# A change to a kernel

A Trainium2 kernel in raw Bass. Each change is traced through the code before it is run; then its result is given, and at the end why.

## The inputs

From the reference program:

~~~python
D_MODEL = 1024
BATCH = 1
SEQ = 512
DEPTH = 1
CHUNK = 64
Q_BLOCK = 128
N_HEADS = 8
HEAD_DIM = 64
ATTN_WIDTH = N_HEADS * 2 * HEAD_DIM
POOL_WINDOWS = (2, 4, 8, 16)
POOL_GROUP = 128
N_POOL_GROUPS = len(POOL_WINDOWS)
POOL_WIDTH = N_POOL_GROUPS * POOL_GROUP
IN_WIDTH = 3 * ATTN_WIDTH + POOL_WIDTH
N_BRANCHES = 2
N_BUCKETS = 32
MAX_DISTANCE = 128
MEM_LEN = 256
X_HEADS = 4
X_HEAD_DIM = D_MODEL // X_HEADS
N_EXPERTS = 32
TOP_K = 4
D_FF = D_MODEL
SWIGLU_ALPHA = 1.702
SWIGLU_LIMIT = 7.0
MOE_BLOCK = 128
EPS = 1e-6
kernel_name = "hybrid_diffattn_pool_moe_chunk_causal"
_drawn_inputs = setup_inputs
def setup_inputs(seed: int = 0) -> dict:
    key = jax.random.key(seed)
    ks = iter(jax.random.split(key, 40))
    L = DEPTH
    f32 = jnp.float32
    def nrm(shape, scale):
        return jax.random.normal(next(ks), shape, f32) * scale
    def gain(shape):
        return 1.0 + nrm(shape, 0.05)
    return {
        "x": nrm((BATCH, SEQ, D_MODEL), 1.0),
        "mem": nrm((BATCH, MEM_LEN, D_MODEL), 1.0),
        "norm_mix_g": gain((L, D_MODEL)),
        "w_in": nrm((L, D_MODEL, IN_WIDTH), D_MODEL ** -0.5),
        "lambda_q1": nrm((L, HEAD_DIM), 0.1),
        "lambda_k1": nrm((L, HEAD_DIM), 0.1),
        "lambda_q2": nrm((L, HEAD_DIM), 0.1),
        "lambda_k2": nrm((L, HEAD_DIM), 0.1),
        "rel_bias": nrm((N_BUCKETS, N_HEADS), 0.5),
        "subln_g": gain((L, 2 * HEAD_DIM)),
        "w_attn_up": nrm((L, ATTN_WIDTH, D_MODEL), ATTN_WIDTH ** -0.5),
        "pool_mix": nrm((L, N_POOL_GROUPS, POOL_GROUP, POOL_GROUP), POOL_GROUP ** -0.5),
        "pool_scale": 1.0 + nrm((L, POOL_WIDTH), 0.1),
        "w_pool_up": nrm((L, POOL_WIDTH, D_MODEL), POOL_WIDTH ** -0.5),
        "w_gate": nrm((L, D_MODEL, N_BRANCHES * D_MODEL), D_MODEL ** -0.5),
        "b_gate": nrm((L, N_BRANCHES * D_MODEL), 0.1),
        "w_out": nrm((L, D_MODEL, D_MODEL), D_MODEL ** -0.5),
        "norm_x_g": gain((L, D_MODEL)),
        "norm_mem_g": gain((L, D_MODEL)),
        "w_xq": nrm((L, D_MODEL, D_MODEL), D_MODEL ** -0.5),
        "w_xkv": nrm((L, D_MODEL, 2 * D_MODEL), D_MODEL ** -0.5),
        "w_xo": nrm((L, D_MODEL, D_MODEL), D_MODEL ** -0.5),
        "norm_ffn_g": gain((L, D_MODEL)),
        "w_router": nrm((L, D_MODEL, N_EXPERTS), D_MODEL ** -0.5),
        "b_router": nrm((L, N_EXPERTS), 0.01),
        "w_gu": nrm((L, N_EXPERTS, D_MODEL, 2 * D_FF), D_MODEL ** -0.5),
        "b_gu": nrm((L, N_EXPERTS, 2 * D_FF), 0.01),
        "w_down": nrm((L, N_EXPERTS, D_FF, D_MODEL), D_FF ** -0.5),
        "b_down": nrm((L, N_EXPERTS, D_MODEL), 0.01),
        "final_norm_g": gain((D_MODEL,)),
    }
def setup_inputs(seed=0):
    import zlib
    import numpy as np
    out = dict(_drawn_inputs(seed))
    spreads = {}
    factors = {'norm_x_g': 4.396, 'b_gu': 8.0, 'b_down': 8.0}
    for name, (base, spread) in spreads.items():
        noise = np.random.default_rng([zlib.crc32(name.encode()), seed]).standard_normal(out[name].shape)
        drawn = base * np.exp(spread * noise) if base else spread * noise
        out[name] = __import__('jax').numpy.asarray(drawn.astype(out[name].dtype))
    for name, factor in factors.items():
        out[name] = (out[name] * factor).astype(out[name].dtype)
    return out
~~~

## The kernel

This version passes the check below. Parts that the changes do not touch are left out, as marked.

~~~python
import math
from contextlib import ExitStack
import concourse.bass as bass
from concourse import mybir
from concourse.alu_op_type import AluOpType as ALU
F32 = mybir.dt.float32
F32R = mybir.dt.float32r
BF16 = mybir.dt.bfloat16
I32 = mybir.dt.int32
U32 = mybir.dt.uint32
ACT = mybir.ActivationFunctionType
AX = mybir.AxisListType
P = 128
D = 1024
KT = D // P
T = 512
TT = T // P
HEADS = 8
HD = 64
WINDOWS = (2, 4, 8, 16)
PAD = 16
CHUNK = 64
MEM = 256
# ... lines 24 to 26 left out
CAP = 96
EXTRA = T * TOPK // CAP
BLOCKS = E + EXTRA + 1
EPS = 1e-6
LAM_INIT = 0.8 - 0.6 * math.exp(0.0)
RELW = 640
NEG = -1e30
LIMIT = 7.0
ALPHA = 1.702
RING = 4
RAWS = 6
FIRST = 3
QTS = (0, 3, 1, 2)
# ... lines 40 to 48 stand in the diff
class Chunk:
    def __init__(self, name, c, index, first_unit, units, emptier, order):
        self.name, self.c, self.index = name, c, index
        self.first_unit, self.units = first_unit, units
        self.end_unit = first_unit + units
        self.emptier = emptier
# ... lines 55 to 61 stand in the diff
            chunks.append(Chunk(name, c, len(chunks), unit, units, emptier, emptied[emptier]))
            unit += units
            emptied[emptier] += 1
    return chunks, unit
# ... lines 66 to 71 stand in the diff
    n = abs(rel)
    large = min(8 + sum(n * n >= 64 * 2 ** j for j in range(1, 9)), 15)
    return (16 if rel > 0 else 0) + (n if n < 8 else large)
# ... lines 75 to 84 left out
def vec_column(name):
    at = 0
    for n, rows in VEC_ROWS:
        if n == name:
            return at
        at += rows
    raise KeyError(name)
def build(nc, A, out):
    with ExitStack() as ctx:
        def at(name, kb, shape, dt=F32):
            return nc.alloc_sbuf_tensor_at(name, shape, dt, offset=SB0 + int(kb * KB))
        small_at = [204 * KB]
        def small(name, shape, dt=F32):
            size = 4 if dt != BF16 else 2
            for n in shape[1:]:
                size *= n
            here = small_at[0]
            small_at[0] += (size + 31) // 32 * 32
            assert SB0 + small_at[0] <= 229344, name
            return nc.alloc_sbuf_tensor_at(name, shape, dt, offset=SB0 + here)
        def sem(name):
            return ctx.enter_context(nc.semaphore(name))
# ... lines 107 to 109 left out
        whi = at("whi", 32, [P, RING, UW], F32R)
        wlo = at("wlo", 64, [P, RING, UW], F32R)
        hThi = at("hThi", 96, [P, KT, T], F32R)
        hTlo = at("hTlo", 112, [P, KT, T], F32R)
# ... lines 114 to 121 left out
        hfT = at("hfT", 112, [P, KT, T])
        x_raw = at("x_raw", 128, [P, TT, D])
# ... lines 124 to 130 stand in the diff
        X = at("X", 160, [P, TT, D])
        kxT = at("kxT", 128, [P, KT, MEM])
# ... lines 133 to 137 left out
        relbias = at("relbias", 184, [P, 2, T])
        zexp = at("zexp", 188, [P, 2, 2, T])
        wts = at("wts", 196, [P, 2, T])
        wtsT = at("wtsT", 200, [P, 2, 4, P])
# ... lines 142 to 172 left out
        ident = small("ident", [P, P])
        ones = small("ones", [P, P], BF16)
        lower = small("lower", [P, P], BF16)
        vecT = small("vecT", [P, 53])
# ... lines 177 to 186 stand in the diff
        def later(name, shape, dt=F32):
            size = 4 if dt != BF16 else 2
# ... lines 189 to 238 left out
        relrow = at("relrow", 147, [P, E, HEADS])
        first16 = at("first16", 198.5, [P, 4, PAD])
        poolw = at("poolw", 200, [P, 4, P])
        ps = ctx.enter_context(nc.psum_tensor("ps", [P, 8, 512], F32))
# ... lines 243 to 247 left out
        hi_done, lo_done, unit_used = sem("hi_done"), sem("lo_done"), sem("unit_used")
        act_emptied, dve_emptied = sem("act_emptied"), sem("dve_emptied")
        x_in = [sem(f"x_in{t}") for t in range(TT)]
        vecs_in, lam_in, rel_in, first_in, poolw_in, mem_in, x_again, wr_in = (
            sem(n) for n in ("vecs_in", "lam_in", "rel_in", "first_in", "poolw_in", "mem_in", "x_again", "wr_in"))
        gains_in, braw_in = sem("gains_in"), sem("braw_in")
        const_step, const_ready = sem("const_step"), sem("const_ready")
        chain = sem("chain")
        vec_ps, vec_ready = sem("vec_ps"), sem("vec_ready")
        sq_done, norm_ready, turned, turn_hi, turn_lo = (
            sem(n) for n in ("sq_done", "norm_ready", "turned", "turn_hi", "turn_lo"))
        lam_dots, lam_exp = sem("lam_dots"), sem("lam_exp")
        biasrep_ready, biasrep_out = sem("biasrep_ready"), sem("biasrep_out")
        bias_in, bias_masked = sem("bias_in"), sem("bias_masked")
        pool_ready, pool_ps, mix_ready, mix_hi, mix_lo = (
            sem(n) for n in ("pool_ready", "pool_ps", "mix_ready", "mix_hi", "mix_lo"))
# ... lines 264 to 270 stand in the diff
        bias3_ready, hf_ready, hf_stored, hfT_ps, hfT_ready = (
            sem(n) for n in ("bias3_ready", "hf_ready", "hf_stored", "hfT_ps", "hfT_ready"))
        rl_ps, top_sub, top_exp, chosen_ready, rank_ps, count_ps, dest_ready, ctl_ready = (
            sem(n) for n in ("rl_ps", "top_sub", "top_exp", "chosen_ready", "rank_ps", "count_ps", "dest_ready",
                             "ctl_ready"))
        table_zeroed, table_filled, table_in = sem("table_zeroed"), sem("table_filled"), sem("table_in")
        late_const = sem("late_const")
        out_first, xo_first = sem("out_first"), sem("xo_first")
        rlT_ps, rlT_ready = sem("rlT_ps"), sem("rlT_ready")
        first_sel_ready, first_ps, first_ready = sem("first_sel_ready"), sem("first_ps"), sem("first_ready")
        zeros_ready = sem("zeros_ready")
# ... lines 282 to 286 left out
        glu_ready, gu_read, sig_ready, t_ready, hid_ready, a_turned, a_hi, a_ready = (
            sem(n) for n in ("glu_ready", "gu_read", "sig_ready", "t_ready", "hid_ready", "a_turned",
                             "a_hi", "a_ready"))
        rows_zeroed, ycur_ready, gate_ready = sem("rows_zeroed"), sem("ycur_ready"), sem("gate_ready")
        y_copied, y_added, moe_done = sem("y_copied"), sem("y_added"), sem("moe_done")
        part_in = [sem(f"part_in{t}") for t in range(TT)]
        fin_sq, fin_ready, out_stored = sem("fin_sq"), sem("fin_ready"), sem("out_stored")
# ... lines 294 to 296 left out
        W = {"q": (A["w_in"][0], 0), "k": (A["w_in"][0], D), "v": (A["w_in"][0], 2 * D), "u": (A["w_in"][0], 3 * D),
             "g0": (A["w_gate"][0], 0), "ya": (A["w_attn_up"][0], 0), "g1": (A["w_gate"][0], D),
             "yb": (A["w_pool_up"][0], 0), "xk": (A["w_xkv"][0], 0), "xv": (A["w_xkv"][0], D),
# ... lines 300 to 306 stand in the diff
            dense_loads = DENSE_UNITS // RING if m % RAWS < RING else 0
            return 16 * (dense_loads + m // RAWS + 1)
        @block.sync
        def _(sp):
# ... lines 311 to 313 left out
            def dense_unit(u):
                ch, half = UNITS[u]
                w, col = W[ch.name]
# ... lines 317 to 319 left out
                dst = raw[:, u % RING, :].rearrange("p (k n) -> p k n", k=4)
# ... lines 321 to 365 left out
        def _(pool):
# ... lines 367 to 369 left out
            pool.wait_ge(const_step, 2)
# ... lines 371 to 374 left out
            pool.dma_start(relrow[:, :, :].rearrange("p b h -> p (b h)"), A["rel_bias"].rearrange(
                "(a b) h -> a (b h)", a=1).broadcast_to([P, E * HEADS])).then_inc(rel_in, 16)
            for n, name in enumerate(("lambda_q1", "lambda_k1", "lambda_q2", "lambda_k2")):
                pool.dma_start(lamrow[:, n, :], A[name][0:1, :].broadcast_to([P, HD])).then_inc(lam_in, 16)
            pool.dma_start(first16[:, :, :].rearrange("p g t -> p (g t)"), A["first_means"].broadcast_to([P, 4 * PAD])
                           ).then_inc(first_in, 16)
# ... lines 381 to 386 stand in the diff
            pool.wait_ge(biasrep_ready, len(BUCKET_RUNS))
# ... lines 388 to 400 stand in the diff
            pool.wait_ge(mix_hi, 4)
            for t in range(MEM // P):
                pool.dma_start(mem_raw[:, t, :], A["mem"][0, t * P:(t + 1) * P, :]).then_inc(mem_in, 16)
            pool.wait_ge(unit_used, OF["xv"][-1].end_unit)
# ... lines 405 to 410 left out
            pool.dma_start(gain_ffn[:, :], A["norm_ffn_g"][0:1, :].broadcast_to([P, D])).then_inc(gains_in, 16)
# ... lines 412 to 427 left out
                   allow_small_or_imprecise_dtypes=True).then_inc(late_const, 1)
            g.iota(iota_s[:, :], [[1, CAP]], base=0, channel_multiplier=0,
# ... lines 430 to 439 stand in the diff
            def gather(block_column, copied, turned_before):
                pool.wait_ge(table_in, 16)
# ... lines 442 to 445 left out
                pool.wait_ge(idx_copied, copied)
                g.indirect_dma_start(out=xg[:, :], out_offset=None, in_=hf_rows,
# ... lines 448 to 454 stand in the diff
            def add_rows(block_column, ready, before=None):
                if before is not None:
# ... lines 457 to 463 left out
                g.indirect_dma_start(out=moe_rows, out_offset=bass.IndirectOffsetOnAxis(ap=ycur[:, 0:1], axis=0),
                                     in_=ybuf[:, :], in_offset=None, compute_op=ALU.add).then_inc(y_added, 16)
# ... lines 466 to 523 left out
        def _(act):
            s = nc.scalar
            prepared = [0]
            def prep(u):
                act.wait_ge(raw_landed[u % RING], landed(u))
                if u >= RING:
                    act.wait_ge(unit_used, u - RING + 1)
                s.activation(whi[:, u % RING, :], raw[:, u % RING, :], ACT.Copy).then_inc(hi_done, 1)
            def prep_to(end):
                while prepared[0] < min(end, DENSE_UNITS + RING):
                    prep(prepared[0])
                    prepared[0] += 1
# ... lines 536 to 545 left out
            def read_chunk(ch, tile, last=4, extra=None, held_back=0):
                act.wait_ge(unit_used, ch.end_unit)
                if extra:
                    act.wait_ge(*extra)
                for i in range(last):
                    ins = tile(i, ps[:, ch.bank + i, :])
                ins.then_inc(act_emptied, 1)
                prep_to(ch.end_unit + RING - held_back)
# ... lines 554 to 557 left out
            for t in range(TT):
# ... lines 559 to 561 left out
                s.activation(junk0[:, :], x_raw[:, t, :], ACT.Square, accum_out=stat[:, NORM_X, t:t + 1]
                             ).then_inc(sq_done, 1)
            prep_to(2)
            act.wait_ge(vec_ready, 1)
            turn_evac(0, OF["u"][0].bank, hThi, vec_column("norm_mix_g"))
# ... lines 567 to 587 stand in the diff
                    kb = QTS[st % TT] + 1
# ... lines 589 to 607 stand in the diff
            act.dma_start(moe_rows[T:, :], zeros[0:CAP, :]).then_inc(rows_zeroed, 16)
# ... lines 609 to 619 stand in the diff
            act.wait_ge(mem_in, 16 * (MEM // P))
            act.wait_ge(rows_zeroed, 16 * (TT + 2))
            squares(NORM_MEM, range(MEM // P), lambda t: mem_raw[:, t, :], junk_mem[:, :])
            def gate1_evac(ch):
                read_chunk(ch, lambda i, b: s.activation(
                    gate1[:, 4 * ch.c + i, :], b, ACT.Sigmoid,
                    bias=vecT[:, bg + 8 + 4 * ch.c + i:bg + 8 + 4 * ch.c + i + 1]))
            gate1_evac(OF["g1"][0])
            mg = vec_column("norm_mem_g")
            for k in range(KT):
                act.wait_ge(turned, KT + k // 2 * 2 + 2)
                s.activation(mThi[:, k, :], ps[:, OF["mt"][0].bank + k // 2, k % 2 * MEM:(k % 2 + 1) * MEM], ACT.Copy,
                             scale=vecT[:, mg + k:mg + k + 1]).then_inc(turn_hi, 1)
# ... lines 633 to 755 left out
        def _(dve):
# ... lines 757 to 759 left out
            def link(ins):
                links[0] += 1
                ins.then_inc(chain, 1)
                dve.wait_ge(chain, links[0])
            def prep_to(end):
                while prepared[0] < min(end, DENSE_UNITS + RING):
                    u = prepared[0]
                    dve.wait_ge(hi_done, u + 1)
                    v_.tensor_tensor(wlo[:, u % RING, :], raw[:, u % RING, :], whi[:, u % RING, :].bitcast(F32),
                                     ALU.subtract).then_inc(lo_done, 1)
                    prepared[0] += 1
            def rstd(sums, width):
                n = sums.shape[-1]
                y, t = newton[:, 0, 0:n], newton[:, 1, 0:n]
                link(v_.tensor_scalar(sums, sums, 1.0 / width, EPS, ALU.mult, ALU.add))
                link(v_.tensor_scalar(y.bitcast(I32), sums.bitcast(I32), -0.5, float(0x5F3759DF), ALU.mult, ALU.add))
                for step in range(3):
                    link(v_.scalar_tensor_tensor(out=t, in0=y, scalar=-0.5, in1=y, op0=ALU.mult, op1=ALU.mult))
                    link(v_.tensor_tensor(t, t, sums, ALU.mult))
                    link(v_.scalar_tensor_tensor(out=sums if step == 2 else y, in0=t, scalar=1.5, in1=y, op0=ALU.add,
                                                 op1=ALU.mult))
            def norm(which, tiles, dst, src):
                dve.wait_ge(sq_done, SQ_BEFORE[which] + tiles[-1] + 1)
                rstd(stat[:, which, tiles[0]:tiles[-1] + 1], D)
                for t in tiles:
                    v_.tensor_scalar(dst(t), src(t), stat[:, which, t:t + 1], None, ALU.mult).then_inc(norm_ready, 1)
            def turn_evac(turn, base, hi, lo, gcol, ks=range(KT)):
                for k in ks:
                    dve.wait_ge(turn_hi, KT * turn + k + 1)
                    v_.scalar_tensor_tensor(out=lo[:, k, :], in0=ps[:, (base + k) % 8, :], scalar=vecT[:, gcol + k:gcol + k + 1],
                                            in1=hi[:, k, :].bitcast(F32), op0=ALU.mult, op1=ALU.subtract
                                            ).then_inc(turn_lo, 1)
# ... lines 792 to 798 stand in the diff
            prep_to(2)
            turn_evac(0, OF["u"][0].bank, hThi, hTlo, vec_column("norm_mix_g"), range(KT // 2, KT))
# ... lines 801 to 815 left out
            for g, w in enumerate(WINDOWS):
# ... lines 817 to 831 left out
                link(v_.scalar_tensor_tensor(out=mixT[:, g, :], in0=padded[cur][:, PAD:], scalar=1.0 / w,
                                             in1=padded[0][:, PAD:], op0=ALU.mult, op1=ALU.subtract))
                link(v_.tensor_tensor(tmp[:, PAD:2 * PAD], padded[cur][:, PAD:2 * PAD], first16[:, g, :], ALU.mult))
# ... lines 835 to 841 stand in the diff
                v_.tensor_scalar(mixT[:, g, :], ps[:, OF["pm"][0].bank + g, :], vecT[:, pcol + g:pcol + g + 1], None,
# ... lines 843 to 894 stand in the diff
                    ins = v_.tensor_tensor(c, ps[:, ch.bank + i, :], c, ALU.mult)
                ins.then_inc(dve_emptied, 1)
                prep_to(ch.end_unit + RING)
            dve.wait_ge(dve_emptied, OF["ya"][-1].emptied)
# ... lines 899 to 1125 left out
            for t in range(0, TT, 2):
                dve.wait_ge(sq_done, 3 * TT + 2 + t + 2)
                rstd(stat[:, NORM_OUT, t:t + 2], D)
                for tt in (t, t + 1):
                    v_.scalar_tensor_tensor(out=fin[:, tt, :], in0=X[:, tt, :],
                                            scalar=stat[:, NORM_OUT, tt:tt + 1], in1=gain_out[:, :],
                                            op0=ALU.mult, op1=ALU.mult).then_inc(fin_ready, 1)
        @block.tensor
        def _(pe):
            t_ = nc.tensor
            def split_product(dst, first, second, start, stop):
                t_.matmul(dst, first[0], second[0], start=start, stop=False)
# ... lines 1138 to 1144 stand in the diff
                free_banks(ch)
                kts = 4 * ch.units
                for half in range(ch.units):
                    u = ch.first_unit + half
                    if ready:
                        pe.wait_ge(ready[0], ready[1][half])
                    pe.wait_ge(lo_done, u + 1)
                    for kk in range(4):
                        k = 4 * half + kk
                        for i in range(tiles):
                            if feature_major:
                                col = kk * 512 + i * P
                                first = (whi[:, u % RING, col:col + P], wlo[:, u % RING, col:col + P])
                                second = (act_hi[:, k, 0:n], act_lo[:, k, 0:n])
                                dst = ps[:, ch.bank + i, 0:n]
                            else:
                                first = (act_hi[:, k, i * P:(i + 1) * P], act_lo[:, k, i * P:(i + 1) * P])
                                second = (whi[:, u % RING, kk * 512:kk * 512 + 512],
                                          wlo[:, u % RING, kk * 512:kk * 512 + 512])
                                dst = ps[:, ch.bank + i, :]
                            mm = split_product(dst, first, second, k == 0, k == kts - 1)
                    mm.then_inc(unit_used, 1)
            def dense_by_tokens(chunks, act_hi, act_lo, first_done):
                for half, ch in enumerate(chunks):
                    free_banks(ch)
                    for c in range(2):
                        for j in range(2):
# ... lines 1172 to 1174 left out
                            for kk in range(4):
                                k = 4 * j + kk
                                for i in range(2):
                                    tok_ = slice((2 * half + i) * P, (2 * half + i + 1) * P)
                                    mm = split_product(
# ... lines 1180 to 1186 left out
            def turn(base, src, ready, before, done, second=None):
                for pair in range(2):
                    for k0 in (0, KT // 2):
                        if pair == 0 and k0 and second is not None:
                            pe.wait_ge(*second)
                        for t in (2 * pair, 2 * pair + 1):
                            pe.wait_ge(ready, before + t + 1)
                            for k in range(k0, k0 + KT // 2):
                                tr = t_.transpose(ps[:, (base + k) % 8, t * P:(t + 1) * P],
                                                  src[t][:, k * P:(k + 1) * P], ident[:, :])
                                if t == TT - 1:
                                    tr.then_inc(done, 1)
            pe.wait_ge(const_ready, 2)
            pe.wait_ge(vecs_in, 16 * len(VEC_ROWS))
            t_.transpose(ps[:, 6, 0:53], vecs[:, :], ident[0:53, 0:53]).then_inc(vec_ps, 1)
            pe.wait_ge(vec_ready, 1)
            turn(OF["u"][0].bank, [x_raw[:, t, :] for t in range(TT)], norm_ready, 0, turned)
# ... lines 1204 to 1265 stand in the diff
            for t in range(MEM // P):
                pe.wait_ge(norm_ready, TT + t + 1)
                for k in range(KT):
                    tr = t_.transpose(ps[:, mt.bank + k // 2, k % 2 * MEM + t * P:k % 2 * MEM + (t + 1) * P],
                                      mem_raw[:, t, k * P:(k + 1) * P], ident[:, :])
                    if t == MEM // P - 1:
                        tr.then_inc(turned, 1)
# ... lines 1273 to 1287 left out
            def cross_logits(st):
                h, qt = st // TT, st % TT
# ... lines 1290 to 1325 left out
            ROUTER, TURNED = OF["xo"][0].bank, OF["xo"][0].bank + 1
# ... lines 1327 to 1443 left out
~~~

## The check

Each version is built for the chip and then run in the instruction-level simulator with its race detector on. The run must end, and the outputs must be finite and agree with the reference within bounds. A version can fail by a data race, a semaphore race, a deadlock, NaN or inf, wrong values, a read of memory that it has not written, or a refusal by the build. The simulator fills memory that was never written with NaN and refuses most reads of bytes that still belong to an earlier tile.

## Change 1, to the kernel above

~~~diff
--- before.py
+++ after.py
@@ -40,9 +40,10 @@
 UW = 2048
 KB = 1024
 SB0 = 16512
-GROUPS = [("u", 1, 2, "dve"), ("q", 2, 2, "act"), ("k", 2, 2, "act"), ("v", 2, 2, "act"),
+GROUPS = [("u", 1, 2, "dve"), ("q", 1, 2, "act"), ("k", 1, 2, "act"), ("v", 1, 2, "act"),
           ("pm", 1, 0, "dve"),
-          ("g0", 2, 2, "act"), ("ya", 2, 2, "dve"), ("g1", 1, 2, "act"), ("mt", 1, 0, "dve"),
+          ("q", 1, 2, "fill"), ("k", 1, 2, "fill"), ("v", 1, 2, "fill"),
+          ("g0", 2, 2, "fill"), ("ya", 2, 2, "dve"), ("g1", 1, 2, "act"), ("mt", 1, 0, "dve"),
           ("g1", 1, 2, "act"), ("yb", 2, 1, "dve"),
           ("xk", 2, 2, "act"), ("xv", 2, 2, "act"), ("out", 2, 2, "dve"), ("xq", 2, 2, "act"),
           ("xo", 2, 2, "dve")]
@@ -55,7 +56,7 @@
         self.emptied = order + 1
         self.bank = 4 * (index % 2)
 def plan_chunks():
-    chunks, unit, emptied = [], 0, {"act": 0, "dve": 0}
+    chunks, unit, emptied = [], 0, {"act": 0, "dve": 0, "fill": 0}
     for name, n, units, emptier in GROUPS:
         for _ in range(n):
             c = sum(ch.name == name for ch in chunks)
@@ -66,6 +67,17 @@
 CHUNKS, DENSE_UNITS = plan_chunks()
 assert DENSE_UNITS % RING == 0
 OF = {name: [c for c in CHUNKS if c.name == name] for name, *_ in GROUPS}
+FILL = OF["q"][1:] + OF["k"][1:] + OF["v"][1:] + OF["g0"]
+TILE_MMS = 3 * KT
+CHUNK_MMS = 4 * TILE_MMS
+STEPS = HEADS * TT
+def filled(it):
+    if it >= STEPS + 2:
+        return CHUNK_MMS * len(FILL)
+    return min(17 * max(min(it + 1, 17), 0) + 9 * max(it - 16, 0), CHUNK_MMS * len(FILL))
+def unit_filled(u):
+    n = u - FILL[0].first_unit
+    return CHUNK_MMS * (n // 2) + (3 * TILE_MMS + TILE_MMS // 2 if n % 2 == 0 else CHUNK_MMS)
 VEC_ROWS = (("norm_mix_g", 8), ("norm_x_g", 8), ("norm_mem_g", 8), ("norm_ffn_g", 8), ("b_gate", 16),
             ("pool_scale", 4), ("subln_g", 1))
 def bucket(rel):
@@ -124,7 +136,7 @@
         qa = at("qa", 128, [P, HEADS, T])
         branch = at("branch", 128, [P, KT, T])
         kT = at("kT", 144, [P, HEADS, T])
-        v = at("v", 160, [P, TT, D])
+        v = at("v", 160, [P, HEADS, TT, P])
         aThi = at("aThi", 144, [P, HEADS, T], F32R)
         aTlo = at("aTlo", 160, [P, HEADS, T], F32R)
         gate1 = at("gate1", 144, [P, KT, T])
@@ -177,10 +189,13 @@
         wr = small("wr", [P, KT, E])
         stat = small("stat", [P, 5, 4])
         lam4 = small("lam4", [P, 8])
-        att = small("att", [P, 2, 8])
+        att = small("att", [P, 4, 8])
         asq = small("asq", [P, P])
         ssa = small("ssa", [P, HEADS * TT])
-        newton = small("newton", [P, 2, HEADS * TT])
+        newton = small("newton", [P, 2, 4])
+        aeps = small("aeps", [P, HEADS * TT])
+        ascale = small("ascale", [P, HEADS * TT])
+        mhalf = small("mhalf", [P, 1])
         gsub = lam4[:, 5:6]
         xst = small("xst", [P, 4, 4])
         late = [196 * KB]
@@ -264,7 +279,11 @@
         logits_ps, z_ready, neg_ready, exp_ready, w_ready, wT_ps, wT_ready, av_ps, av_read, asq_ready = (
             sem(n) for n in ("logits_ps", "z_ready", "neg_ready", "exp_ready", "w_ready", "wT_ps", "wT_ready",
                              "av_ps", "av_read", "asq_ready"))
-        a_normed, aT_ps, aT_hi, aT_lo = (sem(n) for n in ("a_normed", "aT_ps", "aT_hi", "aT_lo"))
+        asum_ready = sem("asum_ready")
+        aeps_ready, ascale_ready, aT_ps, aT_hi, aT_lo = (
+            sem(n) for n in ("aeps_ready", "ascale_ready", "aT_ps", "aT_hi", "aT_lo"))
+        tile_filled, tile_emptied, gate0_ready = sem("tile_filled"), sem("tile_emptied"), sem("gate0_ready")
+        rel_negated = sem("rel_negated")
         merged_f, merged_h, merged_l = sem("merged_f"), sem("merged_h"), sem("merged_l")
         xl_ps, xneg, xexp, xp_ready, xpT_ps, xpT_ready, xo_ps, xo_hi, xo_lo = (
             sem(n) for n in ("xl_ps", "xneg", "xexp", "xp_ready", "xpT_ps", "xpT_ready", "xo_ps", "xo_hi", "xo_lo"))
@@ -300,7 +319,6 @@
              "out": (A["w_out"][0], 0), "xq": (A["w_xq"][0], 0), "xo": (A["w_xo"][0], 0)}
         UNITS = [(ch, h) for ch in CHUNKS for h in range(ch.units)]
         MAIN, TAIL = DENSE_UNITS - 4, DENSE_UNITS
-        STEPS = HEADS * TT
         def landed(u):
             return 16 * (u // RING + 1)
         def moe_landed(m):
@@ -381,6 +399,8 @@
             pool.dma_start(poolw[:, :, :], A["pool_mix"][0].rearrange("g c d -> c g d")).then_inc(poolw_in, 16)
             pool.dma_start(wr[:, :, :], A["w_router"][0].rearrange("(k p) e -> p k e", p=P)).then_inc(wr_in, 16)
             pool.wait_ge(rel_in, 16)
+            g.tensor_scalar(relrow[:, :, :], relrow[:, :, :], -1.0, None, ALU.mult).then_inc(rel_negated, 1)
+            pool.wait_ge(rel_negated, 1)
             for b, c0, c1 in BUCKET_RUNS:
                 g.tensor_copy(biasrep[:, :, c0:c1], relrow[:, b, :].unsqueeze(2).broadcast_to([P, HEADS, c1 - c0])
                               ).then_inc(biasrep_ready, 1)
@@ -388,13 +408,35 @@
             pool.dma_start(bias_rows.rearrange("h p c -> p h c"), biasrep[:, :, :]).then_inc(biasrep_out, 16)
             pool.wait_ge(biasrep_out, 16)
             pool.wait_ge(sq_done, TT)
-            for h in range(HEADS):
-                if h >= 2:
-                    pool.wait_ge(z_ready, 2 * TT * (h - 1))
+            def load_bias(h):
                 src = bass.AP(tensor=bias_rows.tensor, offset=h * P * RELW + P - 1, ap=[[RELW - 1, P], [1, T]])
                 pool.dma_start(relbias[:, h % 2, :], src).then_inc(bias_in, 16)
+            def mask_bias(h):
                 pool.wait_ge(bias_in, 16 * (h + 1))
-                g.memset(relbias[0:CHUNK, h % 2, T - CHUNK:T], NEG).then_inc(bias_masked, 1)
+                g.memset(relbias[0:CHUNK, h % 2, T - CHUNK:T], -NEG).then_inc(bias_masked, 1)
+            g.memset(mhalf[:, :], -0.5).then_inc(const_step, 1)
+            pool.wait_ge(const_step, 3)
+            load_bias(0)
+            mask_bias(0)
+            load_bias(1)
+            mask_bias(1)
+            for st in range(STEPS):
+                pool.wait_ge(exp_ready, 2 * st + 2)
+                g.tensor_scalar(aeps[:, st:st + 1], att[:, st % 4, 4:5], att[:, st % 4, 4:5], 2 * HD * EPS, ALU.mult,
+                                ALU.mult).then_inc(aeps_ready, 1)
+                pool.wait_ge(aeps_ready, st + 1)
+                pool.wait_ge(asq_ready, st + 1)
+                g.tensor_tensor(aeps[:, st:st + 1], aeps[:, st:st + 1], ssa[:, st:st + 1], ALU.add
+                                ).then_inc(asum_ready, 1)
+                pool.wait_ge(asum_ready, st + 1)
+                g.tensor_tensor(ascale[:, st:st + 1], aeps[:, st:st + 1], mhalf[:, :], ALU.pow
+                                ).then_inc(ascale_ready, 1)
+                h = (st + 3) // TT + 1
+                if st % TT == 1 and h < HEADS:
+                    pool.wait_ge(z_ready, 2 * TT * (h - 1))
+                    load_bias(h)
+                if st % TT == 3 and h - 1 < HEADS and h - 1 >= 2:
+                    mask_bias(h - 1)
             pool.wait_ge(av_ps, STEPS)
             g.memset(zeros[:, :], 0.0).then_inc(zeros_ready, 1)
             pool.wait_ge(mix_lo, 4)
@@ -430,10 +472,10 @@
                    allow_small_or_imprecise_dtypes=True).then_inc(late_const, 1)
             g.memset(pick[:, :], 1.0).then_inc(const_step, 1)
             for n in range(3):
-                pool.wait_ge(const_step, 4 + n)
+                pool.wait_ge(const_step, 5 + n)
                 g.affine_select(out=pick[E * n:E * n + E, :], in_=pick[E * n:E * n + E, :], compare_op=ALU.is_equal,
                                 fill=0.0, base=0, pattern=[[-1, E]], channel_multiplier=1).then_inc(const_step, 1)
-            pool.wait_ge(const_step, 7)
+            pool.wait_ge(const_step, 8)
             pool.wait_ge(late_const, 7)
             pool.dma_start(slot_table.rearrange("(s b) a -> s (b a)", b=BLOCKS), empty[:, :, :].rearrange("s b a -> s (b a)")
                            ).then_inc(table_zeroed, 16)
@@ -448,7 +490,7 @@
                                      in_offset=bass.IndirectOffsetOnAxis(ap=idx_cur[:, :], axis=0)
                                      ).then_inc(gathered, 16)
             def select(sel, e, ready, biased=None, used=None):
-                pool.wait_ge(const_step, 7)
+                pool.wait_ge(const_step, 8)
                 if used is not None:
                     pool.wait_ge(biased, used)
                 g.tensor_copy(sel[:, 0:CAP], pick[:, bass.ds(e, 1)].broadcast_to([3 * E, CAP])).then_inc(ready, 1)
@@ -567,21 +609,38 @@
             act.wait_ge(lam_dots, 1)
             s.activation(lam4[:, 2:4], lam4[:, 0:2], ACT.Exp).then_inc(lam_exp, 1)
             prep_to(OF["u"][0].end_unit + RING)
-            for ch in OF["q"]:
-                read_chunk(ch, lambda i, b: s.activation(qa[:, 4 * ch.c + i, :], b, ACT.Copy, scale=HD ** -0.5))
+            read_chunk(OF["q"][0], lambda i, b: s.activation(qa[:, i, :], b, ACT.Copy, scale=-HD ** -0.5))
             act.wait_ge(biasrep_out, 16)
-            for ch in OF["k"]:
-                read_chunk(ch, lambda i, b: s.activation(kT[:, 4 * ch.c + i, :], b, ACT.Copy))
-            for ch in OF["v"]:
-                read_chunk(ch, lambda i, b: s.activation(v[:, i, ch.c * 512:ch.c * 512 + 512], b, ACT.Copy),
-                           held_back=2 * ch.c)
+            read_chunk(OF["k"][0], lambda i, b: s.activation(kT[:, i, :], b, ACT.Copy))
+            read_chunk(OF["v"][0], lambda i, b: s.activation(
+                v[:, 0:4, i, :], b.rearrange("p (h d) -> p h d", h=4), ACT.Copy))
+            def read_tile(n):
+                if n % 4 == 3:
+                    act.wait_ge(unit_used, FILL[n // 4].end_unit)
+                else:
+                    act.wait_ge(tile_filled, 3 * (n // 4) + n % 4 + 1)
+                i, b = n % 4, ps[:, 6 + n % 2, :]
+                if n < 4:
+                    s.activation(qa[:, 4 + i, :], b, ACT.Copy, scale=-HD ** -0.5).then_inc(tile_emptied, 1)
+                elif n < 8:
+                    s.activation(kT[:, 4 + i, :], b, ACT.Copy).then_inc(tile_emptied, 1)
+                elif n < 12:
+                    s.activation(v[:, 4:8, i, :], b.rearrange("p (h d) -> p h d", h=4), ACT.Copy
+                                 ).then_inc(tile_emptied, 1)
+                else:
+                    act.wait_ge(aT_ps, n - 12 + 1)
+                    s.activation(branch[:, n - 12, :], b, ACT.Copy).then_inc(tile_emptied, 1)
+            def turn_head(h):
+                act.wait_ge(aT_ps, h + 1)
+                s.activation(aThi[:, h, :], ps[:, 5, :], ACT.Copy, scale=gsub).then_inc(aT_hi, 1)
+            read = 0
             for it in range(STEPS + 4):
                 if it < STEPS:
                     n = P * (QTS[it % TT] + 1)
-                    act.wait_ge(neg_ready, it + 1)
+                    act.wait_ge(z_ready, 2 * it + 2)
                     for m in range(2):
-                        s.activation(zexp[:, it % 2, m, 0:n], zexp[:, it % 2, m, 0:n], ACT.Exp,
-                                     bias=att[:, it % 2, 2 + m:3 + m], accum_out=att[:, it % 2, 4 + m:5 + m]
+                        s.activation(zexp[:, it % 2, m, 0:n], zexp[:, it % 2, m, 0:n], ACT.Exp, scale=-1.0,
+                                     bias=att[:, it % 4, m:m + 1], accum_out=att[:, it % 4, 4 + m:5 + m]
                                      ).then_inc(exp_ready, 1)
                 st = it - 1
                 if 0 <= st < STEPS:
@@ -589,19 +648,29 @@
                     act.wait_ge(wT_ps, st + 1)
                     if st >= 2:
                         act.wait_ge(av_ps, st - 1)
-                    s.activation(wtsT[:, st % 2, 0:kb, :], ps[:, 4 + st % 2, 0:kb * P].rearrange(
+                    s.activation(wtsT[:, st % 2, 0:kb, :], ps[:, 2, 0:kb * P].rearrange(
                         "p (k q) -> p k q", k=kb), ACT.Copy).then_inc(wT_ready, 1)
-                st = it - 4
+                st = it - 3
                 if 0 <= st < STEPS:
-                    h, qt = st // TT, QTS[st % TT]
-                    act.wait_ge(av_read, st + 1)
+                    act.wait_ge(av_ps, st + 1)
                     if st > 0:
                         act.wait_ge(asq_ready, st)
-                    s.activation(asq[:, :], qa[:, h, qt * P:(qt + 1) * P], ACT.Square,
-                                 accum_out=ssa[:, TT * h + qt:TT * h + qt + 1]).then_inc(asq_ready, 1)
-            for h in range(HEADS):
-                act.wait_ge(aT_ps, h + 1)
-                s.activation(aThi[:, h, :], ps[:, (OF["g0"][0].bank + h) % 8, :], ACT.Copy, scale=gsub).then_inc(aT_hi, 1)
+                    s.activation(asq[:, :], ps[:, 3 + st % 2, 0:P], ACT.Square, accum_out=ssa[:, st:st + 1]
+                                 ).then_inc(asq_ready, 1)
+                if it % TT == 0 and it >= 2 * TT:
+                    turn_head(it // TT - 2)
+                while read < 4 * len(FILL) and filled(it - 1) >= TILE_MMS * (read + 1):
+                    read_tile(read)
+                    read += 1
+                while prepared[0] < FILL[-1].end_unit + RING and filled(it - 2) >= unit_filled(prepared[0] - RING):
+                    prep(prepared[0])
+                    prepared[0] += 1
+            turn_head(HEADS - 1)
+            bg = vec_column("b_gate")
+            for k in range(KT):
+                act.wait_ge(tile_emptied, 12 + k + 1)
+                s.activation(branch[:, k, :], branch[:, k, :], ACT.Sigmoid, bias=vecT[:, bg + k:bg + k + 1]
+                             ).then_inc(gate0_ready, 1)
             act.wait_ge(zeros_ready, 1)
             for t in range(TT):
                 act.dma_start(moe_rows[t * P:(t + 1) * P, :], zeros[:, :]).then_inc(rows_zeroed, 16)
@@ -609,11 +678,6 @@
             act.dma_start(hf_rows[T:, :], zeros[0:CAP, :]).then_inc(rows_zeroed, 16)
             for i in range(4):
                 s.activation(mixhi[:, i, :], mixT[:, i, :], ACT.Copy).then_inc(mix_hi, 1)
-            prep_to(OF["v"][-1].end_unit + RING)
-            bg = vec_column("b_gate")
-            for ch in OF["g0"]:
-                read_chunk(ch, lambda i, b: s.activation(
-                    branch[:, 4 * ch.c + i, :], b, ACT.Sigmoid, bias=vecT[:, bg + 4 * ch.c + i:bg + 4 * ch.c + i + 1]))
             for ch in OF["ya"]:
                 act.wait_ge(dve_emptied, ch.emptied)
                 prep_to(ch.end_unit + RING)
@@ -792,7 +856,8 @@
             dve.wait_ge(vec_ps, 1)
             link(v_.tensor_copy(vecT[:, :], ps[:, 6, 0:53]))
             sub = vec_column("subln_g")
-            v_.tensor_scalar(gsub, vecT[:, sub:sub + 1], 1.0 - LAM_INIT, None, ALU.mult).then_inc(vec_ready, 1)
+            v_.tensor_scalar(gsub, vecT[:, sub:sub + 1], (1.0 - LAM_INIT) * math.sqrt(2 * HD), None, ALU.mult
+                             ).then_inc(vec_ready, 1)
             norm(NORM_X, range(TT), lambda t: x_raw[:, t, :], lambda t: x_raw[:, t, :])
             prep_to(1)
             turn_evac(0, OF["u"][0].bank, hThi, hTlo, vec_column("norm_mix_g"), range(KT // 2))
@@ -835,7 +900,7 @@
                 v_.tensor_tensor(mixT[:, g, 0:PAD], tmp[:, PAD:2 * PAD], padded[0][:, PAD:2 * PAD],
                                  ALU.subtract).then_inc(pool_ready, 1)
                 dve.wait_ge(pool_ready, g + 1)
-            prep_to(OF["v"][-1].end_unit + RING - 2)
+            prep_to(OF["v"][0].end_unit + RING - 2)
             pcol = vec_column("pool_scale")
             for g in range(4):
                 dve.wait_ge(pool_ps, g + 1)
@@ -843,52 +908,53 @@
                                  ALU.mult).then_inc(mix_ready, 1)
             dve.wait_ge(mix_ready, 4)
             v_.memset(newton[:, 0, 0:1], 0.0).then_inc(dve_emptied, 1)
-            for it in range(STEPS + 3):
+            prep_to(OF["v"][0].end_unit + RING)
+            def turn_head(h):
+                dve.wait_ge(aT_hi, h + 1)
+                v_.scalar_tensor_tensor(out=aTlo[:, h, :], in0=ps[:, 5, :], scalar=gsub,
+                                        in1=aThi[:, h, :].bitcast(F32), op0=ALU.mult, op1=ALU.subtract
+                                        ).then_inc(aT_lo, 1)
+            for it in range(STEPS + 4):
                 if it < STEPS:
-                    h, qt, b = it // TT, QTS[it % TT], it % 2
-                    n = P * (qt + 1)
+                    h, b, n = it // TT, it % 2, P * (QTS[it % TT] + 1)
+                    if it >= 2:
+                        dve.wait_ge(w_ready, it - 1)
                     dve.wait_ge(logits_ps, it + 1)
                     dve.wait_ge(bias_masked, h + 1)
                     for m in range(2):
-                        v_.tensor_tensor_reduce(zexp[:, b, m, 0:n], ps[:, 2 * b + m, 0:n], relbias[:, h % 2, T - n:T],
-                                                1.0, -3e38, ALU.add, ALU.max, att[:, b, m:m + 1]).then_inc(z_ready, 1)
-                    dve.wait_ge(z_ready, 2 * it + 2)
-                    v_.tensor_scalar(att[:, b, 2:4], att[:, b, 0:2], -1.0, None, ALU.mult).then_inc(neg_ready, 1)
+                        v_.tensor_tensor_reduce(zexp[:, b, m, 0:n], ps[:, m, 0:n], relbias[:, h % 2, T - n:T],
+                                                1.0, 3e38, ALU.add, ALU.min, att[:, it % 4, m:m + 1]
+                                                ).then_inc(z_ready, 1)
+                st = it - 4
+                if 0 <= st < STEPS:
+                    h, qt = st // TT, QTS[st % TT]
+                    dve.wait_ge(ascale_ready, st + 1)
+                    v_.tensor_scalar(qa[:, h, qt * P:(qt + 1) * P], ps[:, 3 + st % 2, 0:P], ascale[:, st:st + 1], None,
+                                     ALU.mult).then_inc(av_read, 1)
                 st = it - 1
                 if 0 <= st < STEPS:
-                    b, n = st % 2, P * (QTS[st % TT] + 1)
+                    b, n, a = st % 2, P * (QTS[st % TT] + 1), st % 4
                     dve.wait_ge(exp_ready, 2 * st + 2)
-                    link(v_.reciprocal(att[:, b, 6:8], att[:, b, 4:6]))
-                    link(v_.tensor_scalar(zexp[:, b, 1, 0:n], zexp[:, b, 1, 0:n], att[:, b, 7:8], lam4[:, 4:5],
+                    link(v_.reciprocal(att[:, a, 6:7], att[:, a, 5:6]))
+                    link(v_.tensor_scalar(att[:, a, 7:8], att[:, a, 6:7], att[:, a, 4:5], lam4[:, 4:5],
                                           ALU.mult, ALU.mult))
                     if st >= 2:
                         dve.wait_ge(wT_ps, st - 1)
-                    v_.scalar_tensor_tensor(out=wts[:, b, 0:n], in0=zexp[:, b, 0, 0:n], scalar=att[:, b, 6:7],
-                                            in1=zexp[:, b, 1, 0:n], op0=ALU.mult, op1=ALU.add).then_inc(w_ready, 1)
-                    dve.wait_ge(w_ready, st + 1)
-                st = it - 3
-                if 0 <= st < STEPS:
-                    h, qt = st // TT, QTS[st % TT]
-                    dve.wait_ge(av_ps, st + 1)
-                    v_.tensor_copy(qa[:, h, qt * P:(qt + 1) * P], ps[:, 6 + st % 2, 0:P]).then_inc(av_read, 1)
-            dve.wait_ge(asq_ready, STEPS)
-            rstd(ssa[:, :], 2 * HD)
-            for h in range(HEADS):
-                o = qa[:, h, :].rearrange("p (q d) -> p q d", q=TT)
-                v_.tensor_tensor(o, o, ssa[:, h * TT:(h + 1) * TT].unsqueeze(2).broadcast_to([P, TT, P]),
-                                 ALU.mult).then_inc(a_normed, 1)
-            for h in range(HEADS):
-                dve.wait_ge(aT_hi, h + 1)
-                v_.scalar_tensor_tensor(out=aTlo[:, h, :], in0=ps[:, (OF["g0"][0].bank + h) % 8, :], scalar=gsub,
-                                        in1=aThi[:, h, :].bitcast(F32), op0=ALU.mult, op1=ALU.subtract
-                                        ).then_inc(aT_lo, 1)
+                    v_.scalar_tensor_tensor(out=wts[:, b, 0:n], in0=zexp[:, b, 1, 0:n], scalar=att[:, a, 7:8],
+                                            in1=zexp[:, b, 0, 0:n], op0=ALU.mult, op1=ALU.add).then_inc(w_ready, 1)
+                if it % TT == 1 and it > 2 * TT:
+                    turn_head(it // TT - 2)
+                while prepared[0] < FILL[-1].end_unit + RING and filled(it - 3) >= unit_filled(prepared[0] - RING):
+                    prep_to(prepared[0] + 1)
+            turn_head(HEADS - 2)
+            turn_head(HEADS - 1)
             for i in range(4):
                 dve.wait_ge(mix_hi, i + 1)
                 v_.tensor_tensor(mixlo[:, i, :], mixT[:, i, :], mixhi[:, i, :].bitcast(F32),
                                  ALU.subtract).then_inc(mix_lo, 1)
-            prep_to(OF["g0"][-1].end_unit + RING)
+            prep_to(FILL[-1].end_unit + RING)
             for ch in OF["ya"]:
-                dve.wait_ge(act_emptied, OF["g0"][ch.c].emptied)
+                dve.wait_ge(gate0_ready, 4 * ch.c + 4)
                 dve.wait_ge(unit_used, ch.end_unit)
                 for i in range(4):
                     c = branch[:, 4 * ch.c + i, :]
@@ -1138,7 +1204,10 @@
                 t_.matmul(dst, first[0], second[1], start=False, stop=False)
                 return t_.matmul(dst, first[1], second[0], start=False, stop=stop)
             def free_banks(ch):
-                if ch.index >= 2:
+                if ch.name == "ya":
+                    pe.wait_ge(av_read, STEPS)
+                    pe.wait_ge(tile_emptied, 4 * len(FILL))
+                elif ch.index >= 2:
                     old = CHUNKS[ch.index - 2]
                     pe.wait_ge(act_emptied if old.emptier == "act" else dve_emptied, old.emptied)
             def dense(ch, act_hi, act_lo, feature_major, ready=None, n=T, tiles=4):
@@ -1204,62 +1273,108 @@
             halves = (KT // 2, KT)
             dense(OF["u"][0], hThi, hTlo, True, (turn_lo, halves))
             dense(OF["q"][0], hThi, hTlo, True)
-            dense(OF["q"][1], hThi, hTlo, True)
-            for ch in OF["k"]:
-                dense(ch, hThi, hTlo, True)
-            for ch in OF["v"]:
-                dense(ch, hThi, hTlo, False)
+            dense(OF["k"][0], hThi, hTlo, True)
+            dense(OF["v"][0], hThi, hTlo, False)
             pe.wait_ge(poolw_in, 16)
             pe.wait_ge(pool_ready, 4)
             free_banks(OF["pm"][0])
             for g in range(4):
                 t_.matmul(ps[:, OF["pm"][0].bank + g, :], poolw[:, g, :], mixT[:, g, :], start=True, stop=True
                           ).then_inc(pool_ps, 1)
-            pe.wait_ge(act_emptied, OF["v"][-1].emptied)
+            pe.wait_ge(act_emptied, OF["v"][0].emptied)
+            pe.wait_ge(dve_emptied, OF["pm"][0].emptied)
+            def fill():
+                for c, ch in enumerate(FILL):
+                    for i in range(4):
+                        n = 4 * c + i
+                        if n >= 2:
+                            pe.wait_ge(tile_emptied, n - 1)
+                        for half in range(2):
+                            u = ch.first_unit + half
+                            if i == 0:
+                                pe.wait_ge(lo_done, u + 1)
+                            for kk in range(4):
+                                k = 4 * half + kk
+                                if ch.name != "v":
+                                    col = kk * 512 + i * P
+                                    first = (whi[:, u % RING, col:col + P], wlo[:, u % RING, col:col + P])
+                                    second = (hThi[:, k, :], hTlo[:, k, :])
+                                else:
+                                    first = (hThi[:, k, i * P:(i + 1) * P], hTlo[:, k, i * P:(i + 1) * P])
+                                    second = (whi[:, u % RING, kk * 512:kk * 512 + 512],
+                                              wlo[:, u % RING, kk * 512:kk * 512 + 512])
+                                dst = ps[:, 6 + n % 2, :]
+                                t_.matmul(dst, first[0], second[0], start=k == 0, stop=False)
+                                yield
+                                t_.matmul(dst, first[0], second[1], start=False, stop=False)
+                                yield
+                                mm = t_.matmul(dst, first[1], second[0], start=False, stop=k == KT - 1)
+                                if kk == 3 and i == 3:
+                                    mm.then_inc(unit_used, 1)
+                                elif k == KT - 1:
+                                    mm.then_inc(tile_filled, 1)
+                                yield
+            filler = fill()
+            issued = [0]
+            def fill_to(count):
+                while issued[0] < count:
+                    next(filler)
+                    issued[0] += 1
             def logits(st):
                 h, qt = st // TT, QTS[st % TT]
                 n = P * (qt + 1)
-                if st >= 2:
-                    pe.wait_ge(z_ready, 2 * (st - 1))
+                if st >= 1:
+                    pe.wait_ge(z_ready, 2 * st)
+                if st == HEADS // 2 * TT:
+                    pe.wait_ge(tile_emptied, 8)
                 for m in range(2):
-                    mm = t_.matmul(ps[:, 2 * (st % 2) + m, 0:n], qa[m * HD:(m + 1) * HD, h, qt * P:(qt + 1) * P],
+                    mm = t_.matmul(ps[:, m, 0:n], qa[m * HD:(m + 1) * HD, h, qt * P:(qt + 1) * P],
                                    kT[m * HD:(m + 1) * HD, h, 0:n], start=True, stop=True)
                 mm.then_inc(logits_ps, 1)
             logits(0)
+            def turn_head(h):
+                pe.wait_ge(av_read, TT * (h + 1))
+                if h >= 1:
+                    pe.wait_ge(aT_lo, h)
+                for q in range(TT):
+                    tr = t_.transpose(ps[:, 5, q * P:(q + 1) * P], qa[:, h, q * P:(q + 1) * P], ident[:, :])
+                tr.then_inc(aT_ps, 1)
             for it in range(STEPS + 2):
+                third = (filled(it) - filled(it - 1)) // 3
+                if it % TT == 0 and it >= 2 * TT:
+                    turn_head(it // TT - 2)
                 if it + 1 < STEPS:
                     logits(it + 1)
+                fill_to(filled(it - 1) + third)
                 st = it - 1
                 if 0 <= st < STEPS:
                     pe.wait_ge(w_ready, st + 1)
-                    if st >= 2:
-                        pe.wait_ge(wT_ready, st - 1)
+                    if st >= 1:
+                        pe.wait_ge(wT_ready, st)
                     for kb in range(QTS[st % TT] + 1):
-                        tr = t_.transpose(ps[:, 4 + st % 2, kb * P:(kb + 1) * P], wts[:, st % 2, kb * P:(kb + 1) * P],
+                        tr = t_.transpose(ps[:, 2, kb * P:(kb + 1) * P], wts[:, st % 2, kb * P:(kb + 1) * P],
                                           ident[:, :])
                     tr.then_inc(wT_ps, 1)
+                fill_to(filled(it - 1) + 2 * third)
                 st = it - 2
                 if 0 <= st < STEPS:
                     h = st // TT
                     pe.wait_ge(wT_ready, st + 1)
                     if st >= 2:
                         pe.wait_ge(av_read, st - 1)
+                    if st == HEADS // 2 * TT:
+                        pe.wait_ge(tile_emptied, 12)
                     qt = QTS[st % TT]
                     for kb in range(qt + 1):
-                        mm = t_.matmul(ps[:, 6 + st % 2, 0:P], wtsT[:, st % 2, kb, :], v[:, kb, h * P:(h + 1) * P],
+                        mm = t_.matmul(ps[:, 3 + st % 2, 0:P], wtsT[:, st % 2, kb, :], v[:, h, kb, :],
                                        start=kb == 0, stop=kb == qt)
                     mm.then_inc(av_ps, 1)
-            pe.wait_ge(av_read, STEPS)
-            for h in range(HEADS):
-                pe.wait_ge(a_normed, h + 1)
-                for q in range(TT):
-                    tr = t_.transpose(ps[:, (OF["g0"][0].bank + h) % 8, q * P:(q + 1) * P], qa[:, h, q * P:(q + 1) * P], ident[:, :])
-                tr.then_inc(aT_ps, 1)
-            for ch in OF["g0"]:
-                pe.wait_ge(aT_lo, 4 * (ch.c + 1))
-                dense(ch, hThi, hTlo, True)
+                if it < STEPS:
+                    fill_to(filled(it))
+            fill_to(filled(STEPS + 1))
+            turn_head(HEADS - 1)
             for ch in OF["ya"]:
-                dense(ch, aThi, aTlo, True)
+                dense(ch, aThi, aTlo, True, (aT_lo, (4, 8)))
             dense(OF["g1"][0], hThi, hTlo, True)
             mt = OF["mt"][0]
             free_banks(mt)
~~~

### Trace

1. The hunks in order.
- GROUPS: second chunks of q, k, v and all of g0 get the emptier "fill"; pm moves to index 4.
- plan_chunks gains the "fill" key. New names are FILL, TILE_MMS, CHUNK_MMS, filled() and unit_filled(), with STEPS = 32.
- v becomes [P, HEADS, TT, P] at 160 KB.
- Small tiles: att grows to four slots, newton shrinks, and aeps, ascale and mhalf are new.
- Semaphores: a_normed goes and neg_ready is no longer used; asum_ready, aeps_ready, ascale_ready, tile_filled, tile_emptied, gate0_ready and rel_negated arrive.
- Pool: relrow is negated, the mask is -NEG, there is a per-step aeps/ascale loop, and the bias loads are spread over that loop. const_step counts shift by one.
- ACT: q scale is negative; exp takes scale -1 and waits z_ready; asq reads PSUM banks 3 and 4; read_tile and turn_head are interleaved.
- DVE: gsub gains sqrt(128), min replaces max, qa is scaled by ascale, and there are head turns.
- PE: free_banks for ya; fill generator in banks 6 and 7; logits in banks 0 and 1; transposes in bank 2; AV in banks 3 and 4; head turn in bank 5.

2. Space in small(). The limit leaves 229344 - 16512 - 208896 = 3936 bytes. The printed tiles sum as: ident 512, ones 256, lower 256, vecT 224, wr 1024, stat 96, lam4 32, att 128, asq 512, ssa 128, newton 32, aeps 128, ascale 128, mhalf 32, xst 64, which is 3552. The net growth is 128 bytes. Any small tile in the left-out lines is unseen, so only the printed total can be closed, and it fits.

3. Signs of the softmax. qa carries `-HD ** -0.5`, relrow is multiplied by -1.0, and the mask is +1e30. So zexp holds minus the logit, and `3e38, ALU.add, ALU.min` gives minus the maximum. The activation computes exp(-1 * z + bias), which is exp(logit - max). Masked entries give exp(-1e30), which is 0. The arithmetic holds.

4. Normalisation. With s1 in att 4 and s2 in att 5, att 7 = s1/s2 times lam4[:, 4:5]. wts = e0 + att7 * e1, which is s1 times the old weights. aeps = s1² * 128 * EPS plus the sum of squares, and the power -0.5 of it lacks a factor sqrt(128), which gsub supplies. This agrees with the old formula. For pow on Pool the Trainium skill does not say whether it is legal.

5. Operand placement. Pool touches aeps, att, ssa and mhalf only, all SBUF. ACT and DVE read the PSUM banks. Every mhalf read follows `pool.wait_ge(const_step, 3)`, and the later waits rise to 5 + n and 8 in step with the extra increment.

6. PSUM banks. Does logits(st) overwrite banks 0 and 1 too early? `pe.wait_ge(z_ready, 2 * st)` covers both reads of step st - 1. Bank 2: `wT_ready, st` covers the previous copy. Banks 3 and 4 have two readers, ACT asq and DVE scaling; av_read of st - 2 follows ascale_ready, which follows asq_ready, so both reads are covered.

7. att slot reuse. ACT's exp at it = 4 writes att slot 0 columns 4 and 5. Pool reads att[:, 0, 4:5] at st = 0. Is that read ordered before the write? z of step 4 follows DVE iteration 3, whose scaling step is st = -1, so it has no ascale wait. w_ready 3, logits_ps 5 and bias_masked 2 do not pass through Pool's aeps of step 0. At it = 8, DVE has waited ascale_ready 4 (st = 3), while the slot's reader is st = 4. So no printed edge orders this pair. Pool's read can go as soon as exp_ready reaches 2, several steps earlier than the write, so overlap takes a late Pool. It stays a possible race.

8. Bias loads and masks. The facts: before the loop, mask_bias(0) and mask_bias(1) bring bias_masked to 2. In the loop `h = (st + 3) // TT + 1`.
- st = 1: h = 2, wait z_ready 8, load_bias(2).
- st = 3: h = 6 // 4 + 1 = 2, h - 1 = 1, and `h - 1 >= 2` is false, so nothing is masked.
- st = 5: h = 3, wait z_ready 16, load_bias(3).
- st = 7: h = 10 // 4 + 1 = 3, mask_bias(2), the third increment.
The mask for head 2 therefore comes after Pool's work for step 7.

9. What does the consumer need? DVE at it = 8 has h = 2 and executes `dve.wait_ge(bias_masked, h + 1)`, a wait for 3. This stands before the z writes of step 8, so z_ready stays at 16.

10. Can Pool reach st = 7 with z_ready at 16? Its body has `pool.wait_ge(asq_ready, st + 1)`. ACT issues the square of step st in iteration st + 3. ACT iteration 7 does step 4, so asq_ready becomes 5. Iteration 8 begins with `act.wait_ge(z_ready, 2 * it + 2)`, a wait for 18, which is not met. Pool passes st = 4 and stops in st = 5 at asq_ready 6, before load_bias(3). The cycle is: DVE waits for Pool's third mask, Pool waits for ACT's sixth square, and ACT waits for DVE's z of step 8. asq_ready, z_ready and bias_masked have no other printed incrementer, and each engine issues its stream in order.

11. Could Pool's mask run earlier through a different queue order? mask_bias(2) is a Pool instruction behind Pool waits in the same stream. Nothing reorders it past `asq_ready`. The block closes on every schedule.

12. The remaining places, briefly. The filler starts with filled(0) = 17 matmuls and filled(7) = 136, past the first tile of 24, so the fill units are under way. Tile n waits tile_emptied n - 1, and ACT reads tile n only when filled(it - 1) covers it. qa head 4 is guarded by tile_emptied 8 and v by 12. ya waits av_read 32 and tile_emptied 20. None of this supplies the missing mask.

13. Weighing. The unordered att pair in step 7 is possible, and in time the accesses lie far apart. The cycle of steps 8 to 10 is certain at step 8 of 32 whatever the timing. The forecast is a hang: Pool in st = 5, ACT and DVE in iteration 8. The att race is the second candidate, should the detector report it before the stop.

Verdict before the run: it deadlocks (chance of passing: 3 in 100).

### Result

The version failed with a data race.

~~~text
RaceCondition: Single-core race (core 0)
WRITE(att_124) without proper synchronization with prior op READ(att_124) which is Pool instruction #56, but this WRITE is only synchronized with Pool instructions through #55.
Prior Instruction I-618 :  PL TensorScalarPtr wait:S[exp_ready]>=2 out=[dt.float32@aeps_128_set:[[32, 128], [1, 1]]] in=[dt.float32@att_124_set+4:[[32, 128], [1, 1]], dt.float32@att_124_set+4:[[32, 128], [1, 1]], 0.000128] op0=AluOpType.mult reverse0=False op1=AluOpType.mult reverse1=False apply_transpose=False is_tensor_scalar_addr=False is_scalar_tensor_tensor=False is_tensor_tensor_scan=False negate_second_output=False  update:S[aeps_ready]++1
Current Instruction I-1289 : ACT Activation wait:S[z_ready]>=10 out=[dt.float32@zexp_83_set:[[2048, 128], [1, 128]], dt.float32@att_124_set+4:[[32, 128], [1, 1]]] in=[dt.float32@zexp_83_set:[[2048, 128], [1, 128]], dt.float32@att_124_set:[[32, 128], [1, 1]], -1, 0] func=ActivationFunctionType.Exp  update:S[exp_ready]++1
  Fil
~~~

## Trying a fix

Step 7 found this race: Pool I-618 (`exp_ready` >= 2) reads att slot 0 column 4; ACT I-1289 (`z_ready` >= 10, step 4) rewrites it. Waiting `aeps_ready` orders reuse. The stop in steps 8 to 10 and a wrong end count and extra head turn are mended too.

~~~diff
--- before.py
+++ after.py
@@ -73,5 +73,5 @@
 STEPS = HEADS * TT
 def filled(it):
-    if it >= STEPS + 2:
+    if it >= STEPS + 1:
         return CHUNK_MMS * len(FILL)
     return min(17 * max(min(it + 1, 17), 0) + 9 * max(it - 16, 0), CHUNK_MMS * len(FILL))
@@ -436,6 +436,6 @@
                     pool.wait_ge(z_ready, 2 * TT * (h - 1))
                     load_bias(h)
-                if st % TT == 3 and h - 1 < HEADS and h - 1 >= 2:
-                    mask_bias(h - 1)
+                if st % TT == 3 and h < HEADS:
+                    mask_bias(h)
             pool.wait_ge(av_ps, STEPS)
             g.memset(zeros[:, :], 0.0).then_inc(zeros_ready, 1)
@@ -639,4 +639,6 @@
                     n = P * (QTS[it % TT] + 1)
                     act.wait_ge(z_ready, 2 * it + 2)
+                    if it >= 4:
+                        act.wait_ge(aeps_ready, it - 3)
                     for m in range(2):
                         s.activation(zexp[:, it % 2, m, 0:n], zexp[:, it % 2, m, 0:n], ACT.Exp, scale=-1.0,
@@ -947,5 +949,4 @@
                 while prepared[0] < FILL[-1].end_unit + RING and filled(it - 3) >= unit_filled(prepared[0] - RING):
                     prep_to(prepared[0] + 1)
-            turn_head(HEADS - 2)
             turn_head(HEADS - 1)
             for i in range(4):
~~~

The wait puts Pool's read of step it - 4 before ACT's write, and Pool needs only earlier squares. Masking h at st 3, 7 and on gives `bias_masked` 3 before step 8. filled(33) was 442 of 480, which starved ACT and the last tiles; now it is 480. DVE already turns head 6 at it = 33, so the repeat goes. Unseen `const_step` counts, aliasing and Pool's pow remain the risk. Chance of passing: 70 in 100.

The patched version passed the check.

The run confirms the four hunks together, none alone; the patched version was not run on a chip. The patch cures the reuse and gives up a little freedom: exp of step `it` can no longer pass Pool's read of step it - 4. Moving DVE's scaling block before its z writes would order it too. The forecast's "Pool needs only earlier squares" is false: `load_bias` waits on `z_ready` and `mask_bias` on `bias_in` in the same stream.

## Why change 1 failed

A write needs a semaphore path from an earlier read on another engine; the check's detector enforces it, and the Trainium skill's architecture page calls unsynced concurrent access a real hazard. Before the change only DVE read these sums, and it read them before the `neg_ready` increment that ACT's next write to the slot waited for. A chip could be harmed: if Pool lags, it takes the later step's sum. How often is not run.

The trace in hindsight. Step 7 found the exact pair, then step 13 ranked it below the hang because "in time the accesses lie far apart". The detector needs a missing path, not an overlap, and this pair comes at step 4, before the wait of step 8. Taken for the pair at it = 8, step 7's "no printed edge" is false in the version that failed: the z of step 8 waits for `bias_masked` 3, which Pool raises only after its reads through step 7. That mask never comes, as steps 8 to 10 show.

Step 5 says that Pool touches "aeps, att, ssa and mhalf only". It also writes `ascale`, `relrow` and `relbias`; these are in SBUF too, so the placement stays legal.

The hang of steps 8 to 10 stands in the code, though no run shows it. The patched version lacks it.

Step 12 missed two later faults, which no run showed. With `fill_to(filled(STEPS + 1))` stopping at 17·17 + 9·17 = 442 matmuls, `tile_emptied` never reaches 20. And `turn_head(HEADS - 2)` repeats a head that DVE's loop has turned, so it can read bank 5 against PE's head 7.

To carry over. When a change adds a reader on another engine to a rotating buffer, count the newest step of that reader which the overwriting instruction's waits imply. If that is older than the slot's last reader, forecast a race at the first reuse where it falls short, ahead of any hang at a later step.
